# A change to a kernel

A Trainium2 kernel in raw Bass. Each change is traced through the code before it is run; then its result is given, and at the end why.

## The inputs

From the reference program:

~~~python
D_MODEL = 1024
BATCH = 1
SEQ = 512
DEPTH = 1
GRID_W = 64
CTX_LEN = 256
DA_HEADS = 4
DA_HEAD_DIM = 64
DA_V_DIM = 2 * DA_HEAD_DIM
DA_WIDTH = DA_HEADS * DA_V_DIM
HG_HEADS = 4
HG_HEAD_DIM = 128
HG_WIDTH = HG_HEADS * HG_HEAD_DIM
MIX_WIDTH = DA_WIDTH + HG_WIDTH
IN_WIDTH = 3 * DA_WIDTH + 5 * HG_WIDTH
SPLITS = (DA_WIDTH, 2 * DA_WIDTH, 3 * DA_WIDTH, 3 * DA_WIDTH + HG_WIDTH,
          3 * DA_WIDTH + 2 * HG_WIDTH, 3 * DA_WIDTH + 3 * HG_WIDTH, 3 * DA_WIDTH + 4 * HG_WIDTH)
CTX_KV_END = 3 * DA_WIDTH + 3 * HG_WIDTH
CTX_SPLITS = (DA_WIDTH, 2 * DA_WIDTH, 2 * DA_WIDTH + HG_WIDTH, 2 * DA_WIDTH + 2 * HG_WIDTH)
CHUNK = 64
Q_BLOCK = 128
N_EXPERTS = 16
CAPACITY_FACTOR = 2
EXPERT_FF = 1024
ROPE_THETA = 10000.0
NORM_EPS = 1e-6
N_MIXERS = 3
N_LAYERS_A = len(range(0, DEPTH, N_MIXERS))
N_LAYERS_B = len(range(1, DEPTH, N_MIXERS))
N_LAYERS_C = len(range(2, DEPTH, N_MIXERS))
RMS_EPS = 1e-6
D_FF = 4 * D_MODEL
CONV_W = 4
GDN_DK = 128
GDN_DV = 128
def setup_inputs(seed=0):
    out = dict(first_inputs(seed))
    for name, value in second_inputs(seed + 1).items():
        if name != "x":
            out[name + "_2"] = value
    return out
def setup_inputs(seed=0):
    import zlib
    import numpy as np
    out = dict(_drawn_inputs(seed))
    spreads = {}
    factors = {'norm_post_ffn': 3.047,
     'norm_mix_g_2': 3.326,
     'norm_mlp_g_2': 11.962,
     'gdn_o_norm_g_2': 18.12,
     'final_norm_g_2': 7.689}
    for name, (base, spread) in spreads.items():
        noise = np.random.default_rng([zlib.crc32(name.encode()), seed]).standard_normal(out[name].shape)
        drawn = base * np.exp(spread * noise) if base else spread * noise
        out[name] = jnp.asarray(drawn.astype(out[name].dtype))
    for name, factor in factors.items():
        out[name] = (out[name] * factor).astype(out[name].dtype)
    return out
~~~

## The kernel

This version passes the check below. Parts that the changes do not touch are left out, as marked.

~~~python
import math
import numpy as np
import concourse.bass as bass
import concourse.mybir as mybir
F32 = mybir.dt.float32
F32R = mybir.dt.float32r
U8 = mybir.dt.uint8
ALU = mybir.AluOpType
ACT = mybir.ActivationFunctionType
BF16 = mybir.dt.bfloat16
FLOOR = -32768.0
AX = mybir.AxisListType
P = 128
D = 1024
KD = D // P
T = 512
TC = 256
TT = T // P
CT = TC // P
TA = T + TC
AT = TA // P
COLS = 512
GRID_W = 64
HEADS = 4
HD = 64
LAMBDA_INIT = 0.8 - 0.6 * math.exp(0.0)
EPS = 1e-6
EXPERTS = 16
CAP = 2 * T // EXPERTS
FF = 1024
D_FF = 4096
GH = 8
# ... lines 33 to 39 left out
S_ADA, S_IN, S_REST, S_OUT, S_EXP, S_GIN, S_GOUT, S_MLP, S_END = 0, 4, 12, 20, 22, 118, 126, 128, 144
RING = 4
IN_ORDER = (2, 0, 1, 3, 4, 5, 6, 7)
def shape_constants():
    i = np.arange(P)
    ident = np.eye(P, dtype=np.float32)
# ... lines 46 to 52 left out
    after = (i[:, None] > i[None, :]).astype(np.float32)
# ... lines 54 to 69 left out
    both = (up + low)[:half, :-1, :half]
    near = np.concatenate([both, both], axis=0)
# ... lines 72 to 78 left out
def allocate(nc):
# ... lines 80 to 83 left out
    m.ring = place("ring", [P, RING, KD, COLS], 0)
    m.table = place("table", [P, TABLE], 64 * KB)
    m.ident = m.table[:, 0:P]
    m.rot = m.table[:, P:2 * P]
    m.upto = m.table[:, 2 * P:3 * P]
    m.after = m.table[:, 3 * P:4 * P]
# ... lines 90 to 112 left out
    m.eps = place("eps", [P, 1], at)
# ... lines 114 to 117 left out
    def arena(name, shape, kb, dtype=F32):
        size = int(np.prod(shape[1:])) * (1 if dtype == U8 else 4)
        assert kb * KB + size <= 122 * KB + 0, name
        return place(name, shape, work + int(kb * KB), dtype)
    def scratch(name, shape, kb, dtype=F32):
        return place(name, shape, kb * KB, dtype)
    def small(name, shape, at, dtype=F32):
        return place(name, shape, gates + at, dtype)
    m.arena, m.scratch, m.small = arena, scratch, small
    m.bank = nc.alloc_psum_tensor("bank", [P, 8, COLS], F32)
    return m
def slab_source(I, s):
    def cut(w, n, r=0):
        return w[r * D:(r + 1) * D, n * COLS:(n + 1) * COLS].rearrange("(k p) n -> p k n", p=P)
# ... lines 132 to 163 left out
def stream(eng, m, I, first, last, freed=None):
# ... lines 165 to 168 left out
def slab_wait(eng, m, s):
    eng.wait_ge(m.slab_loaded[slot_of(s)], 16 * loads_of(s))
# ... lines 171 to 180 left out
        mm = pe.matmul(out, x, y, start=(start and i == 0), stop=(stop and i == 2))
# ... lines 182 to 189 left out
def modulation(nc, m, I):
# ... lines 191 to 198 left out
    sd = m.arena("sd1", [P, AT], 86.125)
    rstd = m.arena("rstd1", [P, AT], 86.25)
    bank = m.bank
# ... lines 202 to 219 left out
    with nc.Block() as block:
# ... lines 221 to 292 left out
        def _(dve):
# ... lines 294 to 313 left out
            bias = m.vecs[:, V_BADA:V_BADA + 16].rearrange("p (g j) -> p g j", j=4).unsqueeze(3).to_broadcast([P, 4, 4, 2])
# ... lines 315 to 318 left out
def project_in(nc, m, I):
    bank = m.bank
# ... lines 321 to 343 left out
    turns = [u for s in (1, 2) for q in quarters[4 * s:4 * s + 4] for u in q[3][:1]]
# ... lines 345 to 347 left out
    def before(u):
        return max((v for v in range(u) if bank_of[v] == bank_of[u]), default=None)
    lat, ctx = slice(TC, TA), slice(0, TC)
    h_mod, h_hi, h_lo = m.sem("h_modulated"), m.sem("h_hi_ready"), m.sem("h_lo_ready")
    c_mod, c_hi, c_lo = m.sem("hc_modulated"), m.sem("hc_hi_ready"), m.sem("hc_lo_ready")
    w_hi, w_lo = m.sem("in_w_hi_ready"), m.sem("in_w_lo_ready")
# ... lines 354 to 390 left out
    with nc.Block() as block:
# ... lines 392 to 398 left out
        def _(pe):
# ... lines 400 to 405 left out
            for q, (s, i, by_rows, made) in enumerate(quarters):
                pe.wait_ge(w_lo, q + 1)
                hi, lo = [shaped(b, by_rows) for b in bufs[q % NB]]
                for u in made:
                    t0, n, _ = units[u]
                    if before(u) is not None and not (by_rows and i):
                        pe.wait_ge(*emptied(before(u)))
                    if bank_of[u] >= ROT and not (by_rows and i):
                        pe.wait_ge(by_sin, len(turns))
# ... lines 415 to 441 left out
        def _(act):
            def leading(q):
                s, i, by_rows, _ = quarters[q]
                if s > S_IN:
                    slab_wait(act, m, s)
                elif i < 3:
                    act.wait_ge(m.first_part[i], 16)
                else:
                    slab_wait(act, m, s)
                if q >= NB:
                    act.wait_ge(*used(q - NB))
                if q == 12:
                    act.wait_ge(masks_cast, 1)
                act.activation(shaped(bufs[q % NB][0], by_rows), slab_part(m, s, i, by_rows), ACT.Copy).then_inc(w_hi, 1)
            for k in range(KD):
                if k in (2, 4):
                    leading(k // 2 - 1)
                act.activation(m.hT[:, k, ctx], m.hT[:, k, ctx], ACT.Identity,
                               scale=m.a1[:, k, 1:2], bias=m.mod[:, k, 1:2]).then_inc(c_mod, 1)
                act.wait_ge(h_mod, k + 1)
                act.activation(h[0][:, k, lat], m.hT[:, k, lat], ACT.Copy).then_inc(h_hi, 1)
# ... lines 463 to 485 left out
        def _(dve):
            def rest(q):
                s, i, by_rows, _ = quarters[q]
                dve.wait_ge(w_hi, q + 1)
# ... lines 490 to 519 left out
            for k in range(KD):
# ... lines 521 to 523 left out
                dve.tensor_tensor(h[1][:, k, lat], m.hT[:, k, lat], h[0][:, k, lat], ALU.subtract).then_inc(h_lo, 1)
# ... lines 525 to 550 left out
def attention(nc, m, I):
    bank, q, k, v, out = m.bank, m.proj["qT"], m.proj["kT"], m.proj["v"], m.mix_da
# ... lines 553 to 573 left out
    def scores(n, i):
# ... lines 575 to 577 left out
    with nc.Block() as block:
# ... lines 579 to 626 left out
        def _(act):
# ... lines 628 to 633 left out
            for n in range(N + 2):
# ... lines 635 to 645 left out
                if n >= 2:
# ... lines 647 to 649 left out
                    act.activation(out[:, t, h * P:(h + 1) * P], pv, ACT.Copy, scale=ri[:, w, 0:1]).then_inc(pv_out, 1)
        @block.vector
        def _(dve):
            def bias_of(n, i):
                dve.wait_ge(scores_ready, n + 1)
                dve.tensor_reduce(mx[:, n, i:i + 1], scores(n, i), AX.X, ALU.max).then_inc(max_ready, 1)
                dve.wait_ge(max_ready, 2 * n + i + 1)
                dve.tensor_scalar(nb[:, n, i:i + 1], mx[:, n, i:i + 1], -SCALE, None, ALU.mult).then_inc(bias_ready, 1)
            def difference(n):
                dve.wait_ge(exp_ready, 2 * n + 2)
                dve.reciprocal(ri[:, n, :], rs[:, n, :]).then_inc(inv_ready, 1)
# ... lines 661 to 675 left out
def recurrence(nc, m, I):
    bank, q, hv = m.bank, m.proj["hqT"], m.proj["hv"]
    z = (m.proj["zf"], m.proj["zb"])
    kl, qr, S = m.kl, m.qr, m.states
    nL = len(LEVELS)
    H = HEADS
    B = P // 2
    near = m.arena("h_near", [P, H * TT, B], 28)
    spare = [m.scratch("hg_total0", [P, H * TA // 2], 56), m.arena("hg_total1", [P, H * TA // 2], 112)]
    late = [m.arena(f"hg_late{d}", [P, H * TA // 8], 118 + 1.5 * d) for d in range(2)]
    m.rest_rows = m.arena("ada_rows2", [P, 2, COLS], 112)
# ... lines 687 to 693 stand in the diff
    kT = [m.arena(f"hkT{d}", [P, AT, COLS], 32 + 12 * d) for d in range(2)]
    sides = ((1, 0), (0, 1))
    orders = ([0, 1, 2, 3, 4], [1, 0, 5, 4, 3])
# ... lines 697 to 703 stand in the diff
            return late[d][:, at:at + H * TA // 2 ** l]
        src = (z[d][:, :, :].rearrange("p h t -> p (h t)"), spare[d], z[d][:, :, :].rearrange("p h t -> p (h t)"), spare[d])[l]
        return src[:, 0:H * TA // LEVELS[l]]
    def halves(t, L):
        return t[:, :, :].rearrange("p h t -> p (h t)").rearrange("p (n two l) -> p n two l", two=2, l=L)
    def lat_halves(t, L):
        return t[:, :, :].rearrange("p h (n two l) -> p h n two l", two=2, l=L)
    def cut(h):
        return slice(h * P, (h + 1) * P)
    def pair(l):
        b = 2 * (l % 3)
        return bank[:, b:b + 2, :].rearrange("p a n -> p (a n)").rearrange("p (u n) -> p u n", n=B)
    diag_bank = bank[:, 6:8, :].rearrange("p a n -> p (a n)").rearrange("p (u n) -> p u n", n=B)
# ... lines 717 to 721 left out
    k_turned, kT_ready, gain = m.sem("hk_turned"), m.sem("hkT_ready"), m.sem("state_gain")
    state = [m.sem(f"state_ready{d}") for d in range(2)]
    with nc.Block() as block:
        @block.sync
        def _(sp):
            sp.wait_ge(bias_set, 2)
            for g in range(8):
                at = (2 * D + g * COLS)
                q = 32 * (g % 4)
                sp.dma_start(bias[q:q + 1, g // 4, :], I["b_ada"][0:1, at:at + COLS]).then_inc(bias_in, 16)
# ... lines 732 to 735 left out
            sp.dma_start(m.mix_norm_w[:, 0:1], I["da_subln"].rearrange("o p -> p o")).then_inc(weights_in, 16)
            sp.dma_start(m.mix_norm_w[:, 1:2], I["hg_norm"].rearrange("o p -> p o")).then_inc(weights_in, 16)
            stream(sp, m, I, S_REST + 4, S_EXP, lambda s: (rest_done, s - S_REST + 1))
            sp.wait_ge(bias_in, 12 * 16)
            sp.wait_ge(weights_in, 32)
        @block.gpsimd
        def _(pool):
            pool.memset(bias[:, :, :], 0.0).then_inc(bias_set, 1)
            pool.memset(norm[:, :, :], 1.0).then_inc(bias_set, 1)
        @block.vector
        def _(dve):
# ... lines 747 to 753 left out
            def grow_query(d, l, L):
# ... lines 755 to 758 left out
                dve.tensor_tensor(rows, rows, far.to_broadcast([P, H, far.shape[2], L]), ALU.mult).then_inc(q_side[d], 1)
            def grow_key(d, l, L):
# ... lines 761 to 765 left out
                dve.tensor_tensor(rows, rows, far.to_broadcast([P, far.shape[1], L]), ALU.mult).then_inc(k_side[d], 1)
            def read(l):
# ... lines 768 to 770 left out
                mask = m.near_masks[:, l, :].unsqueeze(1).to_broadcast([P, H * TT, B])
                dve.copy_predicated(near[:, :, :], mask, pair(l)).then_inc(read_out, 1)
            for d in range(2):
                dve.tensor_tensor(qr[d][:, :, :], q[:, :, :], z[d][:, :, TC:TA], ALU.mult).then_inc(q_side[d], 1)
# ... lines 775 to 784 left out
                    grow_query(d, l, L)
                if l < cross:
                    read(l)
            dve.wait_ge(rest_done, 8)
            dve.wait_ge(bias_in, 12 * 16)
# ... lines 790 to 795 stand in the diff
                if j == 0:
                    dve.tensor_copy(S[d][:, 0], bank[:, b, :]).then_inc(state[d], 1)
                    continue
                if j == 1:
                    dve.wait_ge(total_ready[d], nL)
                dve.wait_ge(state[d], j)
                for h in range(H):
                    at = h * AT + orders[d][j]
# ... lines 804 to 809 stand in the diff
                qh, kh = sides[d]
                out = pair(l)
                for h in range(H):
                    for c in range(TT):
                        u = h * TT + c
                        if L < B:
                            for i in range(2):
                                at = c * P + i * B
                                mm = pe.matmul(out[i * B:(i + 1) * B, u, :].rearrange("p (n two l) -> p n two l", two=2, l=L)[:, :, qh, :],
                                               kl[d][:, h, TC + at:TC + at + B],
                                               qr[d][:, h, at:at + B].rearrange("p (n two l) -> p n two l", two=2, l=L)[:, :, qh, :],
                                               start=True, stop=True)
                        else:
                            t, s = c * P + qh * B, c * P + kh * B
                            mm = pe.matmul(out[kh * B:(kh + 1) * B, u, :], kl[d][:, h, TC + s:TC + s + B],
                                           qr[d][:, h, t:t + B], start=True, stop=True)
                mm.then_inc(product[d], 1)
            def diagonal():
                for h in range(H):
                    for c in range(TT):
                        for d in range(2):
                            for i in range(2):
                                at = c * P + i * B
                                mm = pe.matmul(diag_bank[i * B:(i + 1) * B, h * TT + c, :], kl[d][:, h, TC + at:TC + at + B],
                                               q[:, h, at:at + B], start=(d == 0), stop=(d == 1), skip_group_check=True)
                mm.then_inc(diag, 1)
            diagonal()
            for l, L in enumerate(LEVELS):
# ... lines 838 to 846 left out
                for j in ((0, 1), (2,), (3,), (4,), (5,), (6,), (7,))[l]:
                    slab_wait(pe, m, S_REST + j)
                    ada_rows(pe, m, 6, m.ring[:, slot_of(S_REST + j)].rearrange("p a b -> p (a b)"), 8, j, 0, 7).then_inc(rest_done, 1)
            for g, (d, c) in enumerate(turns):
# ... lines 851 to 853 left out
                if g >= 4:
                    pe.wait_ge(kT_ready, g - 3)
                for h in range(H):
                    mm = pe.transpose(bank[:, b, cut(h)], kl[d][:, h, cut(c)], m.ident)
                mm.then_inc(k_turned, 1)
            for n, (d, j) in enumerate(gains):
                pe.wait_ge(kT_ready, min(n + 3, len(turns)))
                if n == 0:
# ... lines 862 to 873 stand in the diff
            act.activation(near[:, :, :], diag_bank, ACT.Copy).then_inc(diag_out, 1)
            for t in range(TT):
                for h in range(HEADS):
                    n = t * HEADS + h
                    if n:
                        act.wait_ge(squared, n)
                    act.activation(squares[:, :], m.mix_da[:, t, h * P:(h + 1) * P], ACT.Square, accum_out=m.da_ss[:, t, h:h + 1]).then_inc(squared, 1)
            for d in range(2):
                qh, kh = sides[d]
                act.wait_ge(product[d], nL)
                act.activation(m.scores[kh * B:(kh + 1) * B, :, :].rearrange("p h (c n) -> p (h c) n", n=P)[:, :, qh * B:(qh + 1) * B],
                               pair(cross)[kh * B:(kh + 1) * B], ACT.Copy).then_inc(cross_out, 1)
            for g, (d, c) in enumerate(turns):
                act.wait_ge(k_turned, g + 1)
                if c == orders[d][0]:
                    act.wait_ge(total_ready[d], 4)
                    act.wait_ge(q_side[d], 4)
                act.activation(kT[d][:, c, :], bank[:, 2 + g % 4, :], ACT.Copy).then_inc(kT_ready, 1)
# ... lines 892 to 898 stand in the diff
    n.ready, n.squared, n.rooted, n.inverse, n.gated, n.added = [
        m.sem(f"{tag}_{s}") for s in ("ready", "squared", "rooted", "inverse", "gated", "added")]
    n.summed = m.sem(f"{tag}_summed")
    n.squared2, n.rooted2, n.inverse2, n.scaled, n.scaled_act, n.turned = [
        m.sem(f"{tag}_{s}") for s in ("squared2", "rooted2", "inverse2", "scaled", "scaled_act", "turned")]
# ... lines 904 to 913 left out
    def act_first(act, t):
        for i in range(2):
            act.wait_ge(n.ready, 2 * t + i + 1)
            act.activation(xn[:, t, cols(i)], bank[:, 2 * t + i, :], ACT.Square, accum_out=st[:, i, t:t + 1]).then_inc(n.squared, 1)
        act.wait_ge(n.summed, t + 1)
        act.activation(st[:, 3, t:t + 1], st[:, 2, t:t + 1], ACT.Sqrt, bias=m.eps[:, :], scale=1.0 / D).then_inc(n.rooted, 1)
    def act_second(act, t):
# ... lines 921 to 923 left out
        act.activation(st[:, 6, t:t + 1], st[:, 5, t:t + 1], ACT.Sqrt, bias=m.eps[:, :], scale=1.0 / D).then_inc(n.rooted2, 1)
        if weight is None:
            src, dst = part(t, 1)
            act.wait_ge(n.inverse2, t + 1)
            act.activation(dst, src, ACT.Copy, scale=st[:, 7, t:t + 1]).then_inc(n.scaled_act, 1)
    def dve_gate(dve, t):
        for i in range(2):
            dve.wait_ge(n.squared, 2 * t + i + 1)
            if i:
                dve.tensor_tensor(st[:, 2, t:t + 1], st[:, 0, t:t + 1], st[:, 1, t:t + 1], ALU.add).then_inc(n.summed, 1)
            dve.tensor_tensor(gated(t)[:, cols(i)], bank[:, 2 * t + i, :], gate[:, cols(i)], ALU.mult).then_inc(n.gated, 1)
    def dve_add(dve, t):
# ... lines 936 to 939 left out
        dve.wait_ge(n.rooted, t + 1)
        dve.reciprocal(st[:, 4, t:t + 1], st[:, 3, t:t + 1]).then_inc(n.inverse, 1)
        dve.wait_ge(n.inverse, t + 1)
        dve.wait_ge(n.gated, 2 * t + 2)
        dve.scalar_tensor_tensor(out=x[:, t, :], in0=gated(t), scalar=st[:, 4, t:t + 1], in1=x[:, t, :],
                                 op0=ALU.mult, op1=ALU.add).then_inc(n.added, 1)
    def dve_second(dve, t):
        dve.wait_ge(n.rooted2, t + 1)
        dve.reciprocal(st[:, 7, t:t + 1], st[:, 6, t:t + 1]).then_inc(n.inverse2, 1)
# ... lines 949 to 966 left out
    bank = m.bank
# ... lines 968 to 986 left out
        mm = product3(pe, m.bank[:, u, cols], (w[0][:, k, :], w[1][:, k, :]), (h[0][:, k, cols], h[1][:, k, cols]),
                      k == 0, k == KD - 1)
    return mm
def mix_and_project(nc, m, I):
    bank, hv, hg, da = m.bank, m.proj["hv"], m.proj["hg"], m.mix_da
    sq = m.arena("mix_square", [P, 2, COLS], 24)
    sel = m.cos.rearrange("p (g n) -> p g n", g=4)
# ... lines 994 to 1011 stand in the diff
    m.router_in = m.sem("router_in")
    m.x_kept = m.sem("x2_kept")
    m.w_router = m.arena("w_router", [P, KD, 32], 117)
    fold = m.arena("fold_groups", [P, EXPERTS], 102.5)
    partial = m.arena("logit_parts", [P, 2, P], 103)
    zeroed, fold_ready, parts_ready, parts_out = [m.sem(f"router_{n}") for n in ("zeroed", "fold", "parts", "parts_out")]
    gated = m.arena("out1_gated", [P, 2, D], 94)
    st = m.arena("out1_stats", [P, 8, TT], 102)
    n = norm_steps(m, "out1", m.x, m.xn2, st, m.gate1, lambda t: gated[:, t % 2, :], quarters=True)
# ... lines 1021 to 1023 left out
    def weight(half, g):
        return m.ring[:, (S_OUT + half) % RING, 4 * g:4 * g + 4, :]
# ... lines 1026 to 1029 left out
    with nc.Block() as block:
        @block.sync
        def _(sp):
# ... lines 1033 to 1039 left out
            sp.wait_ge(gated_out, TT)
# ... lines 1041 to 1053 left out
        def _(pe):
            def turn_mix(t):
                pe.wait_ge(gated_out, t + 1)
# ... lines 1057 to 1065 left out
            def product_hi(t, half):
# ... lines 1067 to 1069 left out
                pe.wait_ge(w_hi_out, 2 * half + 2)
                for k in range(KD):
                    pe.matmul(out, m.mixT[:, k, cols], w_hi[:, half, k, :], start=(k == 0), stop=False)
                pe.wait_ge(mix_lo, 2 * t + 2)
                for k in range(KD):
                    pe.matmul(out, a_lo[:, t % 2, k, :], w_hi[:, half, k, :], start=False, stop=False)
            def product_lo(t, half):
                out = bank[:, 2 * t + half, :]
                cols = slice(t * P, (t + 1) * P)
                pe.wait_ge(w_lo_out, 2 * half + 2)
# ... lines 1080 to 1082 left out
            def logits(t):
# ... lines 1084 to 1087 left out
                for k in range(KD):
                    g = 32 * (k % 4)
                    mm = pe.matmul(bank[g:g + 32, 1, t * P:(t + 1) * P], m.w_router[:, k, :], m.h2T[:, k, t * P:(t + 1) * P],
                                   start=(k < 4), stop=(k >= 4), skip_group_check=True)
                mm.then_inc(parts_ready, 1)
            def folded(t):
                pe.wait_ge(parts_out, t + 1)
                if t == 0:
                    pe.wait_ge(fold_ready, 1)
                pe.matmul(bank[:, 0, t * EXPERTS:(t + 1) * EXPERTS], partial[:, t % 2, :], fold[:, :], start=True, stop=True)
            for c in range(TT):
# ... lines 1099 to 1109 stand in the diff
            pe.wait_ge(gated_out, 2)
            product_hi(0, 0)
            product_hi(0, 1)
            turn_mix(1)
            product_lo(0, 0)
# ... lines 1115 to 1118 left out
            for b in range(2):
                for j in range(4):
                    mm = pe.transpose(bank[:, 6 + b, j * P:(j + 1) * P],
                                      m.rest_rows[:, b, :].rearrange("p (q j) -> p j q", j=4)[:, j, :], m.ident)
            mm.then_inc(cols_ready, 1)
            pe.wait_ge(gated_out, TT)
# ... lines 1125 to 1142 left out
        def _(act):
            def leading(half, g):
                if g == 0:
                    slab_wait(act, m, S_OUT + half)
                act.activation(w_hi[:, half, 4 * g:4 * g + 4, :], weight(half, g), ACT.Copy,
                               scale=m.mix_w[:, 4 * g:4 * g + 1]).then_inc(w_hi_out, 1)
            def mix_leading(t):
                for i in range(2):
                    act.wait_ge(mix_turned, 2 * t + i + 1)
                    act.activation(m.mixT[:, 4 * i:4 * i + 4, t * P:(t + 1) * P], turned_half(t, i), ACT.Copy).then_inc(mix_hi, 1)
# ... lines 1153 to 1155 left out
            def take(t):
                act.wait_ge(n.turned, 2 * t + 1)
                if t == 0:
                    act.wait_ge(a2_ready, 1)
                for k in range(4):
                    ins = act.activation(m.h2T[:, k, t * P:(t + 1) * P], bank[:, 2 * t, k * P:(k + 1) * P], ACT.Identity,
                                         scale=m.a2[:, k:k + 1], bias=m.mod[:, 16 + k, 0:1])
                ins.then_inc(h_act, 1)
# ... lines 1164 to 1171 stand in the diff
                    act.wait_ge(summed, c - 1)
                act.activation(sq[:, c % 2, :], bank[:, c, :], ACT.Square).then_inc(squared, 1)
# ... lines 1174 to 1191 stand in the diff
            for t in range(TT):
                if t + 1 < TT:
                    mix_leading(t + 1)
                if t == 0:
                    gate_rows(1, m.gate2[:, :])
# ... lines 1197 to 1205 left out
        def _(dve):
            def rest(half, g):
                dve.wait_ge(w_hi_out, 2 * half + g + 1)
                dve.scalar_tensor_tensor(out=weight_lo(half)[:, 4 * g:4 * g + 4, :], in0=weight(half, g), scalar=m.mix_w[:, 4 * g:4 * g + 1],
                                         in1=w_hi[:, half, 4 * g:4 * g + 4, :], op0=ALU.mult, op1=ALU.subtract).then_inc(w_lo_out, 1)
# ... lines 1211 to 1214 left out
                                      ALU.subtract).then_inc(mix_lo, 1)
            def take(t):
                dve.wait_ge(n.turned, 2 * t + 2)
                for k in range(4, KD):
# ... lines 1219 to 1231 stand in the diff
            def finish(c):
                dve.wait_ge(rooted, c + 1)
                dve.reciprocal(rstd[:, c, 0:HEADS], sd[:, c, 0:HEADS]).then_inc(inverse, 1)
                dve.wait_ge(inverse, c + 1)
                for h in range(HEADS):
                    cut = slice(h * P, (h + 1) * P)
# ... lines 1238 to 1249 stand in the diff
            rest(0, 1)
            rest(1, 0)
            rest(1, 1)
            mix_rest(1)
            finish(2)
            finish(3)
            dve.wait_ge(o_ready, TT)
            dve.tensor_reduce(fold[:, :], m.ident.rearrange("p (g n) -> p n g", g=4)[:, 0:EXPERTS, :], AX.X, ALU.add).then_inc(fold_ready, 1)
# ... lines 1258 to 1280 left out
def route(nc, m, I):
    bank = m.bank
# ... lines 1283 to 1300 left out
    with nc.Block() as block:
# ... lines 1302 to 1322 left out
        def _(dve):
# ... lines 1324 to 1327 left out
            dve.tensor_tensor(lg[:, :, :], raw, st[:, 0, :].unsqueeze(2).to_broadcast([P, TT, E]), ALU.subtract).then_inc(logit_less, 1)
# ... lines 1329 to 1331 left out
            dve.tensor_tensor(aff[:, :, :], ex[:, :, :], st[:, 2, :].unsqueeze(2).to_broadcast([P, TT, E]), ALU.mult).then_inc(aff_ready, 1)
# ... lines 1333 to 1342 left out
def output_norms(m, done):
    bank, x, xn = m.bank, m.x, m.xn3
# ... lines 1345 to 1357 left out
    w_hi, w_lo = m.sem("gdn_ahead_hi"), m.sem("gdn_ahead_lo")
# ... lines 1359 to 1364 left out
    def leading(act, q):
        act.activation(shaped(m.gdn_ahead[q][0], False), slab_part(m, S_GIN, q, False), ACT.Copy).then_inc(w_hi, 1)
    def rest(dve, q):
        hi, lo = [shaped(b, False) for b in m.gdn_ahead[q]]
        dve.wait_ge(w_hi, q + 1)
        dve.tensor_tensor(lo, slab_part(m, S_GIN, q, False), hi, ALU.subtract).then_inc(w_lo, 1)
    def first_act(act):
        act.activation(unused[:, :], m.eps[:, :], ACT.Sqrt).then_inc(roots_in, 1)
        slab_wait(act, m, S_GIN)
# ... lines 1374 to 1446 left out
def experts(nc, m, I):
    bank = m.bank
    H = CAP
# ... lines 1450 to 1473 left out
    summed = m.sem("expert_sum_added")
# ... lines 1475 to 1481 left out
    with nc.Block() as block:
# ... lines 1483 to 1490 left out
        def _(pe):
            def gather(i):
                pe.wait_ge(onehot_ready, i + 1)
                if i >= 2:
                    pe.wait_ge(summed, NS * (i - 1))
# ... lines 1496 to 1506 left out
            def up_product(e, name, b, part_ready, ready):
                for r in range(2):
                    s = at[name, e, r]
                    slab_wait(pe, m, s)
# ... lines 1511 to 1521 left out
            def down_product(e):
# ... lines 1523 to 1525 left out
                for r in range(2):
                    s = at["d", e, r]
                    slab_wait(pe, m, s)
# ... lines 1529 to 1572 left out
        def _(act):
            def take_in(i):
                act.wait_ge(gathered, i + 1)
                for k in range(4):
                    ins = act.activation(xin[:, k, :], bank[:, 0, k * P:(k + 1) * P], ACT.Identity,
                                         scale=m.a2[:, k:k + 1], bias=m.mod[:, 16 + k, 0:1])
# ... lines 1579 to 1664 left out
def gdn_project(nc, m, I):
    bank = m.bank
# ... lines 1667 to 1680 left out
    w_hi, w_lo = m.sem("gdn_w_hi_ready"), m.sem("gdn_w_lo_ready")
# ... lines 1682 to 1690 left out
    with nc.Block() as block:
# ... lines 1692 to 1701 left out
        def _(pe):
            def both(k, cols):
# ... lines 1704 to 1787 left out
        def _(act):
            def leading(q):
                slab_wait(act, m, S_GIN + q // 4)
                if q >= AHEAD + NB:
                    act.wait_ge(used, q - NB + 1)
                act.activation(shaped(bufs[q % NB][0], q >= QKV), slab_part(m, S_GIN + q // 4, q % 4, q >= QKV),
                               ACT.Copy).then_inc(w_hi, 1)
# ... lines 1795 to 1834 left out
def gdn_pairs(nc, m, I):
    bank = m.bank
    B = P // 2
# ... lines 1838 to 1842 left out
    inverse = m.arena("gdn_inv_length", [P, TT, GH], 120.375)
# ... lines 1844 to 1864 left out
    squared, k_out, v_out, summed, rooted = [m.sem(f"gdn_{n}") for n in ("squared", "k_out", "v_out", "sums", "rooted")]
# ... lines 1866 to 1886 left out
    with nc.Block() as block:
# ... lines 1888 to 1992 left out
        def _(dve):
# ... lines 1994 to 2024 left out
            for p in range(NP):
# ... lines 2026 to 2038 left out
                for h in range(4):
                    cut = slice(h * P, (h + 1) * P)
# ... lines 2041 to 2053 left out
def gdn_inverse(nc, m, I):
    bank = m.bank
    B = P // 2
# ... lines 2057 to 2059 left out
    w_in, sig, gated = m.sem("gdn_norm_w_in"), m.sem("gdn_gate_sig_ready"), m.sem("gdn_gated")
    X = m.arena("inv_X", [P, 2, 2, G, B], 112)
    masks = m.arena("inv_masks", [P, len(LEVELS), B], 120.5, U8)
    ident, upper = m.inv_ident, m.inv_upper
# ... lines 2064 to 2213 left out
def gdn_scan(nc, m, I):
    bank = m.bank
    NB = TT * 2
    S = m.arena("gdn_state", [P, 2, COLS], 112)
# ... lines 2218 to 2220 left out
    ks_ready, r_ready, new_ready, new_out, late_ready, qs_ready, o_ready, ds_ready, oi_ready, o_out, s_ready = [
# ... lines 2222 to 2224 left out
    def cut(h):
        return slice(h * P, (h + 1) * P)
    with nc.Block() as block:
# ... lines 2228 to 2264 left out
        def _(act):
            act.activation(unused[:, :], m.eps[:, :], ACT.Sqrt)
            for c in range(TT):
# ... lines 2268 to 2278 left out
                for g in range(2 if c else 0):
# ... lines 2280 to 2282 left out
                    for h in range(4):
                        ins = act.activation(oi[:, g, cut(h)], bank[:, 2 + g, cut(h)], ACT.Copy,
                                             scale=m.decays[:, 0, c, 4 * g + h:4 * g + h + 1])
# ... lines 2286 to 2335 left out
def gate_steps(m):
# ... lines 2337 to 2339 left out
    sd = m.arena("gdn_o_sd", [P, TT, GH], 120.5)
    rstd = m.arena("gdn_o_rstd", [P, TT, GH], 121)
    n = Shared()
    n.squared, n.added, n.summed, n.rooted, n.inverse, n.scaled, n.done = [
        m.sem(f"gdn_gate_{s}") for s in ("squared", "added", "summed", "rooted", "inverse", "scaled", "done")]
# ... lines 2345 to 2361 left out
    def act_scale(act, t):
        act.wait_ge(n.inverse, t + 1)
        for h in range(GH):
            cut = slice(h * P, (h + 1) * P)
# ... lines 2366 to 2373 left out
def gdn_project_out(nc, m, I):
    bank = m.bank
# ... lines 2376 to 2386 left out
    w_hi, w_lo = m.sem("mlp_ahead_hi"), m.sem("mlp_ahead_lo")
# ... lines 2388 to 2400 left out
    with nc.Block() as block:
# ... lines 2402 to 2469 left out
        def _(act):
# ... lines 2471 to 2476 left out
            def ahead(q):
                act.wait_ge(raw_in[q], 16)
                act.activation(shaped(m.mlp_bufs[q][0], False), raw[q][:, :, :], ACT.Copy).then_inc(w_hi, 1)
# ... lines 2480 to 2505 left out
        def _(dve):
# ... lines 2507 to 2516 left out
            def ahead(q):
                hi, lo = [shaped(b, False) for b in m.mlp_bufs[q]]
                dve.wait_ge(w_hi, q + 1)
# ... lines 2520 to 2553 left out
def mlp(nc, m, I, out):
    bank, x = m.bank, m.x
# ... lines 2556 to 2567 left out
    w_hi, w_lo = m.sem("mlp_w_hi_ready"), m.sem("mlp_w_lo_ready")
    used = m.sem("mlp_w_used")
    relu, squared = m.sem("mlp_relu_ready"), m.sem("mlp_squared")
    up_hi, up_lo = m.sem("up_hi_ready"), m.sem("up_lo_ready")
    added = m.sem("mlp_added")
    w_in, sums, roots, inverse = m.sem("final_w_in"), m.sem("final_sums"), m.sem("final_roots"), m.sem("final_inverse")
# ... lines 2574 to 2576 left out
        return sum(n is None for _, _, _, n in quarters[:q])
    with nc.Block() as block:
# ... lines 2579 to 2612 left out
        def _(act):
            def leading(q):
                s, i, _, n = quarters[q]
                slab_wait(act, m, s)
                act.wait_ge(used, q - NB + 1)
                act.activation(shaped(bufs[q % NB][0], n is not None), slab_part(m, s, i, n is not None), ACT.Copy).then_inc(w_hi, 1)
            for q, (s, i, g, n) in enumerate(quarters):
                if n is None:
                    u = ups(q)
                    act.wait_ge(used, q + 1)
                    if u >= 2:
                        act.wait_ge(squared, u - 1)
# ... lines 2625 to 2627 left out
                if n is None:
                    act.wait_ge(squared, u + 1)
                    act.activation(up[0][:, u % KD, :], sq[:, u % 2, :], ACT.Copy).then_inc(up_hi, 1)
            for t in range(TT):
# ... lines 2632 to 2638 left out
                act.activation(st[:, 1, t:t + 1], st[:, 0, t:t + 1], ACT.Sqrt, bias=m.eps[:, :], scale=1.0 / D).then_inc(roots, 1)
        @block.gpsimd
        def _(pool):
            for u in range(GROUPS * KD):
# ... lines 2643 to 2645 left out
                pool.tensor_tensor(sq[:, u % 2, :], r[:, u % 2, :], r[:, u % 2, :], ALU.mult).then_inc(squared, 1)
        @block.vector
        def _(dve):
            def rest(q):
                s, i, _, n = quarters[q]
                dve.wait_ge(w_hi, q + 1 - AHEAD)
# ... lines 2652 to 2666 left out
            for t in range(TT):
                dve.wait_ge(roots, t + 1)
                dve.reciprocal(st[:, 2, t:t + 1], st[:, 1, t:t + 1]).then_inc(inverse, 1)
                dve.wait_ge(inverse, t + 1)
# ... lines 2671 to 2682 left out
        mm = pe.matmul(m.bank[q:q + 32, b + g // 4, :], m.silu_c[:, k, :], w[:, g * COLS:(g + 1) * COLS],
                       start=(k == first), stop=(k == last), skip_group_check=True)
# ... lines 2685 to 2692 left out
def build(nc, I, out, stop=None, dump=None):
# ... lines 2694 to 2705 left out
    m.mix_da = m.arena("mix_da", [P, TT, COLS], 84)
    m.scores = m.arena("scores", [P, HEADS, T], 16)
    m.da_ss = m.arena("da_ss", [P, TT, HEADS], 121.5)
    m.mix_w = m.arena("mix_w", [P, 2 * HEADS], 121.75)
    m.states = (m.arena("states0", [P, 5, COLS], 92), m.arena("states1", [P, 5, COLS], 102))
    m.kl = (m.scratch("hk0", [P, HEADS, TA], 32), m.scratch("hk1", [P, HEADS, TA], 44))
    m.qr = (m.arena("hqr0", [P, HEADS, T], 0), m.arena("hqr1", [P, HEADS, T], 8))
# ... lines 2713 to 2732 left out
    m.negA = m.scratch("gdn_negA", [P, NB, 4, P], 0)
    m.inv = m.scratch("gdn_inv", [P, NB, 4, P], 16)
    m.rates = m.small("rates", [P, TT, 2 * GH], 0)
    m.beta = m.small("beta", [P, TT, GH], 256)
    m.neg_beta = m.small("neg_beta", [P, TT, GH], 384)
    m.neg_beta_decay = m.small("neg_beta_decay", [P, TT, GH], 512)
    m.g = m.small("g_log", [P, TT, GH], 640)
    m.decays = m.small("decays", [P, 3, TT, GH], 768)
    m.q_eps = m.small("q_eps", [P, TT, GH], 1152)
    m.xn4 = m.arena("xn4", [P, TT, D], 80)
    held = []
    def sem(name):
        held.append(nc.alloc_semaphore(name))
        return held[-1]
    m.sem = sem
    for stage in STAGES:
        stage(nc, m, I)
        if stage in RELEASE:
            nc.clear_and_free_semaphores(held)
            nc.all_engine_barrier()
            held.clear()
        if stop == stage.__name__:
            dump(nc, m)
            return
    mlp(nc, m, I, out)
STAGES = [modulation, project_in, attention,
# ... lines 2759 to 2765 stand in the diff
        "mlp_w2_2", "gdn_w_in_2", "gdn_conv_w_2", "gdn_a_log_2", "gdn_dt_bias_2", "gdn_o_norm_g_2", "gdn_w_out_2",
        "final_norm_g_2"]
def kernel(**inputs):
    import concourse.bacc as bacc
    from concourse.bass_utils import run_bass_kernel_spmd
# ... lines 2771 to 2773 left out
    I = {name: nc.dram_tensor(name, a.shape, mybir.dt.from_np(a.dtype), kind="ExternalInput").ap()
         for name, a in arrays.items()}
# ... lines 2776 to 2779 left out
~~~

## The check

Each version is built for the chip and then run in the instruction-level simulator with its race detector on. The run must end, and the outputs must be finite and agree with the reference within bounds. A version can fail by a data race, a semaphore race, a deadlock, NaN or inf, wrong values, a read of memory that it has not written, or a refusal by the build. The simulator fills memory that was never written with NaN and refuses most reads of bytes that still belong to an earlier tile.

## Change 1, to the kernel above

~~~diff
--- before.py
+++ after.py
@@ -687,7 +687,6 @@
     bias = m.small("ada_bias_rows", [P, 2, COLS], 4 * KB)
     norm = m.arena("ada_norm_rows", [P, 2, COLS], 24)
     rest_done, weights_in = m.sem("rest_done"), m.sem("mix_weights_in")
-    m.mix_norm_w = m.small("mix_norm_w", [P, 2], 0)
     squares = m.arena("da_square", [P, P], 121)
     squared = m.sem("da_squared")
     bias_set, bias_in, bias_added = m.sem("ada_bias_set"), m.sem("ada_bias_in"), m.sem("ada_bias_added")
@@ -697,7 +696,15 @@
     turns = [(d, c) for d in range(2) for c in orders[d]]
     gains = [(d, j) for d in range(2) for j in range(len(orders[d]))]
     cross = nL - 1
-    gain_bank = (0, 1, 6, 7, 4, 5, 2, 3, 0, 1)
+    gain_bank = (0, 1, 6, 7, 4, 5, 6, 7, 4, 5)
+    scores_out = m.sem("h_scores_out")
+    m.mix_norm_w = m.small("mix_norm_w", [P, 2], 0)
+    da, w = m.mix_da, m.mix_norm_w
+    da_sd = m.small("da_sd", [P, TT * HEADS], 64)
+    da_rstd = m.small("da_rstd", [P, TT * HEADS], 128)
+    w_hi = m.scratch("out_w_hi", [P, 2, KD, COLS], 32, F32R)
+    m.out_w_hi, m.out_w_hi_ready = w_hi, m.sem("out_w_hi_ready")
+    mix_w_ready, da_rooted, da_inverse = m.sem("mix_w_ready"), m.sem("mix_da_rooted"), m.sem("mix_da_inverse")
     def total(d, l):
         if l >= 4:
             at = H * TA // 8 - H * TA // 2 ** (l - 1)
@@ -790,6 +797,9 @@
             dve.tensor_tensor(m.rest_rows[:, :, :], bank[:, 6:8, :], bias[:, :, :], ALU.add).then_inc(bias_added, 1)
             dve.wait_ge(bias_added, 1)
             dve.tensor_tensor(m.rest_rows[:, :, :], m.rest_rows[:, :, :], norm[:, :, :], ALU.mult).then_inc(bias_added, 1)
+            dve.wait_ge(weights_in, 32)
+            dve.tensor_scalar(m.mix_w[:, 0:HEADS], w[:, 0:1].to_broadcast([P, HEADS]), 1.0 - LAMBDA_INIT, None, ALU.mult).then_inc(mix_w_ready, 1)
+            dve.tensor_copy(m.mix_w[:, HEADS:2 * HEADS], w[:, 1:2].to_broadcast([P, HEADS])).then_inc(mix_w_ready, 1)
             for n, (d, j) in enumerate(gains):
                 dve.wait_ge(gain, n + 1)
                 b = gain_bank[n]
@@ -804,6 +814,11 @@
                     ins = dve.scalar_tensor_tensor(out=S[d][:, j, cut(h)], in0=S[d][:, j - 1, cut(h)], scalar=total(d, nL)[:, at:at + 1],
                                                    in1=bank[:, b, cut(h)], op0=ALU.mult, op1=ALU.add)
                 ins.then_inc(state[d], 1)
+            dve.wait_ge(da_rooted, 1)
+            dve.reciprocal(da_rstd[:, :], da_sd[:, :]).then_inc(da_inverse, 1)
+            dve.wait_ge(da_inverse, 1)
+            both = da[:, :, :].rearrange("p t (h v) -> p (t h) v", v=P)
+            dve.tensor_tensor(both, both, da_rstd[:, :].unsqueeze(2).to_broadcast([P, TT * HEADS, P]), ALU.mult)
         @block.tensor
         def _(pe):
             def levels(l, L, d):
@@ -862,12 +877,22 @@
                     pe.wait_ge(cross_out, 2)
                 if n == 2:
                     pe.wait_ge(bias_added, 1)
-                if n >= 8:
-                    pe.wait_ge(state[0], n - 7)
+                if n >= 6:
+                    before, held = gains[n - 4]
+                    pe.wait_ge(state[before], held + 1)
                 c = orders[d][j]
                 for h in range(H):
                     mm = pe.matmul(bank[:, gain_bank[n], cut(h)], kT[d][:, c, cut(h)], hv[:, c, cut(h)], start=True, stop=True)
                 mm.then_inc(gain, 1)
+            pe.wait_ge(scores_out, 2)
+            pe.wait_ge(kT_ready, len(turns))
+            for c in range(TT):
+                pe.wait_ge(state[0], c + 2)
+                for h in range(H):
+                    pe.matmul(bank[:, c, cut(h)], m.scores[:, h, cut(c)], hv[:, CT + c, cut(h)], start=True, stop=False,
+                              skip_group_check=True)
+                    pe.matmul(bank[:, c, cut(h)], qr[0][:, h, cut(c)], S[0][:, 1 + c, cut(h)], start=False, stop=False,
+                              skip_group_check=True)
         @block.scalar
         def _(act):
             act.wait_ge(diag, 1)
@@ -892,7 +917,15 @@
             act.wait_ge(read_out, cross)
             for i in range(2):
                 act.activation(m.scores[i * B:(i + 1) * B, :, :].rearrange("p h (c n) -> p (h c) n", n=P)[:, :, i * B:(i + 1) * B],
-                               near[i * B:(i + 1) * B], ACT.Copy)
+                               near[i * B:(i + 1) * B], ACT.Copy).then_inc(scores_out, 1)
+            act.wait_ge(squared, TT * HEADS)
+            act.activation(da_sd[:, :], m.da_ss[:, :, :].rearrange("p t h -> p (t h)"), ACT.Sqrt, bias=m.eps[:, :],
+                           scale=1.0 / P).then_inc(da_rooted, 1)
+            act.wait_ge(mix_w_ready, 2)
+            slab_wait(act, m, S_OUT)
+            for g in range(2):
+                act.activation(w_hi[:, 0, 4 * g:4 * g + 4, :], m.ring[:, S_OUT % RING, 4 * g:4 * g + 4, :], ACT.Copy,
+                               scale=m.mix_w[:, 4 * g:4 * g + 1]).then_inc(m.out_w_hi_ready, 1)
 def norm_steps(m, tag, x, xn, st, gate=None, gated=None, weight=None, quarters=False):
     bank = m.bank
     n = Shared()
@@ -994,18 +1027,15 @@
     sel_ready, gates_ready, gates_out, cols_ready, quarter_in = [
         m.sem(f"rest_{n}") for n in ("sel_ready", "gates", "gates_out", "cols", "quarter_in")]
     mod_ready, a2_ready = m.sem("rest_mod"), m.sem("a2_ready")
-    sd = m.arena("mix_sd", [P, TT + 1, TT * HEADS], 120)
+    sd = m.arena("mix_sd", [P, TT, HEADS], 120)
     ss = m.arena("mix_ss", [P, TT, HEADS], 120.5)
-    rstd = m.arena("mix_rstd", [P, TT + 1, TT * HEADS], 121)
-    o_ready, squared, summed, rooted, inverse, gated_out, da_scaled = [
-        m.sem(f"mix_{n}") for n in ("o_ready", "squared", "summed", "rooted", "inverse", "gated", "da_scaled")]
-    da_rooted, da_inverse = m.sem("mix_da_rooted"), m.sem("mix_da_inverse")
-    mix_w_ready = m.sem("mix_w_ready")
-    w = m.mix_norm_w
-    w_hi = m.scratch("out_w_hi", [P, 2, KD, COLS], 32, F32R)
+    rstd = m.arena("mix_rstd", [P, TT, HEADS], 121)
+    o_ready, squared, summed, rooted, inverse, gated_out = [
+        m.sem(f"mix_{n}") for n in ("o_ready", "squared", "summed", "rooted", "inverse", "gated")]
+    w_hi = m.out_w_hi
     w_lo = m.scratch("out_w_lo", [P, 2, KD, COLS], 0, F32R)
     a_lo = m.arena("mixT_lo", [P, 2, KD, P], 104, F32R)
-    w_hi_out, w_lo_out = m.sem("out_w_hi_ready"), m.sem("out_w_lo_ready")
+    w_hi_out, w_lo_out = m.out_w_hi_ready, m.sem("out_w_lo_ready")
     mix_turned, mix_hi, mix_lo = m.sem("mix_turned"), m.sem("mixT_hi_ready"), m.sem("mixT_lo_ready")
     turn_bank = (4, 4, 4, 6)
     x_in = m.sem("x_again")
@@ -1099,11 +1129,9 @@
                 lat = slice(c * P, (c + 1) * P)
                 for h in range(HEADS):
                     cut = slice(h * P, (h + 1) * P)
-                    pe.matmul(bank[:, c, cut], m.scores[:, h, lat], hv[:, CT + c, cut], start=True, stop=False)
-                    pe.matmul(bank[:, c, cut], m.qr[0][:, h, lat], m.states[0][:, 1 + c, cut], start=False, stop=False)
-                    mm = pe.matmul(bank[:, c, cut], m.qr[1][:, h, lat], m.states[1][:, 1 + TT - 1 - c, cut], start=False, stop=True)
+                    mm = pe.matmul(bank[:, c, cut], m.qr[1][:, h, lat], m.states[1][:, 1 + TT - 1 - c, cut], start=False, stop=True,
+                                   skip_group_check=True)
                 mm.then_inc(o_ready, 1)
-            pe.wait_ge(da_scaled, 1)
             turn_mix(0)
             pe.wait_ge(sel_ready, 1)
             gates(0)
@@ -1164,8 +1192,6 @@
             def take_parts(t):
                 act.wait_ge(parts_ready, t + 1)
                 act.activation(partial[:, t % 2, :], bank[:, 1, t * P:(t + 1) * P], ACT.Copy).then_inc(parts_out, 1)
-            act.activation(sd[:, TT, :], m.da_ss[:, :, :].rearrange("p t h -> p (t h)"), ACT.Sqrt, bias=m.eps[:, :],
-                           scale=1.0 / P).then_inc(da_rooted, 1)
             def square(c):
                 act.wait_ge(o_ready, c + 1)
                 if c >= 2:
@@ -1174,18 +1200,15 @@
             def root(c):
                 act.wait_ge(summed, c + 1)
                 act.activation(sd[:, c, 0:HEADS], ss[:, c, :], ACT.Sqrt, bias=m.eps[:, :], scale=1.0 / P).then_inc(rooted, 1)
-            act.wait_ge(mix_w_ready, 2)
-            leading(0, 0)
             square(0)
-            leading(0, 1)
             square(1)
             root(0)
+            root(1)
+            square(2)
+            square(3)
+            mix_leading(0)
             leading(1, 0)
-            square(2)
-            root(1)
-            square(3)
             root(2)
-            mix_leading(0)
             root(3)
             leading(1, 1)
             gate_rows(0, m.gate1[:, :])
@@ -1219,13 +1242,6 @@
                     ins = dve.tensor_scalar(m.h2T[:, k, t * P:(t + 1) * P], bank[:, 2 * t + 1, (k - 4) * P:(k - 3) * P],
                                             m.a2[:, k:k + 1], m.mod[:, 16 + k, 0:1], ALU.mult, ALU.add)
                 ins.then_inc(h_dve, 1)
-            dve.tensor_scalar(m.mix_w[:, 0:HEADS], w[:, 0:1].to_broadcast([P, HEADS]), 1.0 - LAMBDA_INIT, None, ALU.mult).then_inc(mix_w_ready, 1)
-            dve.tensor_copy(m.mix_w[:, HEADS:2 * HEADS], w[:, 1:2].to_broadcast([P, HEADS])).then_inc(mix_w_ready, 1)
-            dve.wait_ge(da_rooted, 1)
-            dve.reciprocal(rstd[:, TT, :], sd[:, TT, :]).then_inc(da_inverse, 1)
-            dve.wait_ge(da_inverse, 1)
-            both = da[:, :, :].rearrange("p t (h v) -> p (t h) v", v=P)
-            dve.tensor_tensor(both, both, rstd[:, TT, :].unsqueeze(2).to_broadcast([P, TT * HEADS, P]), ALU.mult).then_inc(da_scaled, 1)
             def total_squares(c):
                 dve.wait_ge(squared, c + 1)
                 dve.tensor_reduce(ss[:, c, :], heads(sq[:, c % 2, :]), AX.X, ALU.add).then_inc(summed, 1)
@@ -1238,12 +1254,12 @@
                     ins = dve.scalar_tensor_tensor(out=hg[:, c, cut], in0=bank[:, c, cut], scalar=rstd[:, c, h:h + 1], in1=hg[:, c, cut],
                                                    op0=ALU.mult, op1=ALU.mult)
                 ins.then_inc(gated_out, 1)
+            dve.tensor_copy(sel, m.ident.rearrange("p (g n) -> p g n", g=4)[:, :, 0:1].to_broadcast([P, 4, P])).then_inc(sel_ready, 1)
             total_squares(0)
             total_squares(1)
             finish(0)
+            finish(1)
             total_squares(2)
-            finish(1)
-            dve.tensor_copy(sel, m.ident.rearrange("p (g n) -> p g n", g=4)[:, :, 0:1].to_broadcast([P, 4, P])).then_inc(sel_ready, 1)
             total_squares(3)
             mix_rest(0)
             rest(0, 0)
@@ -2759,7 +2775,7 @@
           recurrence, mix_and_project, route,
           experts, gdn_project, gdn_pairs, gdn_inverse, gdn_scan,
           gdn_project_out]
-RELEASE = (recurrence, gdn_project, gdn_inverse)
+RELEASE = (mix_and_project, gdn_project, gdn_inverse)
 USED = ["x", "c", "ctx", "c_ctx", "w_ada", "b_ada", "norm_pre_mix", "norm_post_mix", "norm_pre_ffn", "norm_post_ffn",
         "w_in", "da_lambda_q1", "da_lambda_k1", "da_lambda_q2", "da_lambda_k2", "da_subln", "hg_lower_bound",
         "hg_norm", "w_out", "w_router", "w_gate", "w_up", "w_down", "norm_mix_g_2", "norm_mlp_g_2", "mlp_w1_2",
~~~

### Trace

1. The diff, hunk by hunk.
   - `m.mix_norm_w` moves a few lines down, still `small` at 0.
   - `gain_bank` becomes (0,1,6,7,4,5,6,7,4,5). New in `recurrence` are `scores_out`, `da_sd` (small, 64), `da_rstd` (small, 128), `w_hi` (scratch, 32 KB) and the semaphores for the early mix weights and the DA norm.
   - DVE in `recurrence` gains the `m.mix_w` writes, and later the reciprocal and scaling of `mix_da`.
   - PE in `recurrence` gets a new bank-reuse wait for n >= 6, then the first two of three output matmuls per head into banks 0 to 3.
   - ACT in `recurrence` increments `scores_out`, takes the DA root, and writes half 0 of `w_hi`.
   - `mix_and_project` loses those pieces. Its `sd` and `rstd` shrink, and PE keeps only the third matmul with `start=False`.
   - ACT and DVE orders in the mix stage change, and the `da_scaled` wait goes.
   - `RELEASE` replaces `recurrence` by `mix_and_project`.

2. Gain banks. Does each gain matmul find its bank free? `gains` gives n=0..4 for d=0 and n=5..9 for d=1.
   - n=0 uses bank 0 after `cross_out` 2. `LEVELS` has 7 entries by the printed tuple, so `pair(6)` is banks 0 and 1, read by then.
   - n=2 and n=3 use banks 6 and 7 after `bias_added` 1.
   - n=4 uses bank 4 and waits `kT_ready` 7. The last transpose there is g=6, its seventh copy. n=5 uses bank 5 with `kT_ready` 8, and g=7 is the eighth.
   - n=6 waits for `gains[2]`=(0,2), so `state[0]` >= 3. n=7 waits `state[0]` >= 4, n=8 `state[0]` >= 5, and n=9 `gains[5]`=(1,0), so `state[1]` >= 1. Each matches the previous reader of the same bank. DVE reaches those increments with gains n-4 and earlier only, so there is no cycle.

3. Early output matmuls, ordering. Bank 0 was read by DVE at (0,0) and bank 1 at (0,1); c=0 waits `state[0]` >= 2, which covers both. Banks 2 and 3 were last read by ACT at g=8 and g=9, and `pe.wait_ge(kT_ready, len(turns))` asks for 10. `S[0][:, 1 + c]` is written at j=1+c, whose increment brings `state[0]` to c+2: 2 for c=0, 4 for c=2, 5 for c=3. The near blocks of `m.scores` are covered by `scores_out` 2 and the cross blocks by `cross_out` 2. Nothing races here.

4. Early output matmuls, accumulation. Is the sum still whole when the third matmul comes a stage later? The printed order for c=0 in bank 0 is:
   - h=0: `start=True` on columns 0 to 127, then `start=False` on the same columns.
   - h=1: `start=True` on columns 128 to 255, then `start=False`.
   - h=2 and h=3 the same at 256 and 384.
   - In `mix_and_project`: `start=False, stop=True` on h=0, 1, 2, 3.

   The Trainium skill's PSUM page states that a first matmul clears the has_written bits of the whole 2 KiB bank on the quadrants it writes, and that a matmul without the flag overwrites where the bit is clear. All these outputs cover 128 partitions, so all four quadrants are involved, and a bank is exactly the four heads' 512 columns.

5. Running the bits for bank 0. After both h=0 matmuls, columns 0-127 are set. The h=1 start clears all 512 columns and sets 128-255. The h=2 start clears again and sets 256-383. The h=3 start clears again and sets 384-511. At the end of `recurrence` only the columns of h=3 are set; the data of h=0, 1, 2 is intact but its bits are clear.

   The mix stage's matmul for h=0 therefore replaces the local and forward partial sum by `qr[1]` times `states[1]` alone. Heads 1 and 2 go the same way; head 3 adds. Banks 1, 2 and 3 repeat the pattern for c=1, 2, 3. In the old code all three matmuls of one head ran before the next head's start, so a cleared bit never mattered. `skip_group_check=True` drops the check that could object; it changes no bit.

6. Does other code in the file dodge this in a way that would hold here too? `diagonal()` finishes both d for a column block before the next block starts, with i=0 and i=1 in different quadrants. `logits` puts k%4 in separate quadrants and closes k>=4 before the next t. Neither leaves a group open across a later start in its own bank and quadrant. The new code does.

7. `w_hi` in `recurrence`. Half 0 takes 32 to 48 KB, over `hk0` (32 to 44) and part of `hk1` (44 to 56). Could kl still be read? ACT has passed `k_turned` 10, `product[d]` nL and `diag`, so PE's reads of kl are complete. The total scratch at 56 KB lies beyond. The slab source is ring slot 0 (20 % 4), at 0 to 16 KB, guarded by `slab_wait`. `m.mix_w` is guarded by `mix_w_ready` 2. Closed.

8. DA norm. `da_sd` is 64 bytes at 64 and `da_rstd` 64 bytes at 128, adjacent without overlap and clear of `mix_norm_w` (8 bytes at 0) and of the bias rows at 4 KB. The square root waits `squared` 16, the reciprocal waits `da_rooted`, and the multiply waits `da_inverse`. The scaling ends inside the recurrence block, before PE's `turn_mix(0)` in the next one.

9. Mix-stage orders. `w_hi_out` now starts at 2, and `leading(1,0)`, `leading(1,1)` bring 3 and 4, matching `2 * half + g + 1`. ACT's root(0), root(1) need `summed` 1 and 2, which DVE gives before `finish(0)`. `square(2)` and `square(3)` need `summed` 1 and 2. `mix_leading(0)` needs `finish(0)`, already possible. root(2) and root(3) need `summed` 3 and 4, given before DVE's `mix_rest(0)`. No cycle appears.

10. `RELEASE`. Keeping `out_w_hi_ready` alive over the stage boundary needs the release moved. The later users of `m.x_kept`, now cleared after the mix stage, are on omitted lines, and the semaphore total cannot be formed; neither is settled here.

11. Weighing. Step 5 is certain on every schedule, since PE writes in program order: heads 0, 1 and 2 of the gated recurrence lose two of three terms in all 512 rows. The RMS norm that follows rescales the remainder to unit size, so the error stays of the size of the values, enters `mixT`, the router and everything later. The numbers stay finite. The forecast is a run that ends with wrong outputs; the release of `x_kept` is a lesser, unproven risk.

Verdict before the run: it gives wrong values (chance of passing: 4 in 100).

### Result

The version failed with a semaphore race.

~~~text
SemaphoreRace: Pool (I-4817) clears semaphore 216:x2_kept from 64 to 0 but is not ordered after these increments of it, which may then land after it:
  SP (I-4128) (incremented it to 16)
  SP (I-4130) (incremented it to 32)
  SP (I-4132) (incremented it to 48)
  SP (I-4140) (incremented it to 64)
~~~

## Trying a fix

Pool's clear of `x2_kept` from 64 to 0 is the release that `RELEASE = (mix_and_project, ...)` places after the mix stage. SP's four increments, 16 to 64, are asynchronous DMA completions; their wait is likely in a later stage, so nothing orders the clear after them. The original release after `recurrence` preceded this semaphore's allocation. Only `out_w_hi_ready` has to outlive that release, with its count of 2. Restoring `recurrence` and allocating that one semaphore outside `held` supplies both; waiting for `x_kept` before the clear would still erase counts that later stages likely await. The fault of trace step 5 stands behind it: each head's `start=True` clears the other open heads' bits in the bank. Only h=0 may start; h=1, 2 and 3 then overwrite on clear bits.

~~~diff
--- before.py
+++ after.py
@@ -704,5 +704,5 @@
     da_rstd = m.small("da_rstd", [P, TT * HEADS], 128)
     w_hi = m.scratch("out_w_hi", [P, 2, KD, COLS], 32, F32R)
-    m.out_w_hi, m.out_w_hi_ready = w_hi, m.sem("out_w_hi_ready")
+    m.out_w_hi = w_hi
     mix_w_ready, da_rooted, da_inverse = m.sem("mix_w_ready"), m.sem("mix_da_rooted"), m.sem("mix_da_inverse")
     def total(d, l):
@@ -890,5 +890,5 @@
                 pe.wait_ge(state[0], c + 2)
                 for h in range(H):
-                    pe.matmul(bank[:, c, cut(h)], m.scores[:, h, cut(c)], hv[:, CT + c, cut(h)], start=True, stop=False,
+                    pe.matmul(bank[:, c, cut(h)], m.scores[:, h, cut(c)], hv[:, CT + c, cut(h)], start=(h == 0), stop=False,
                               skip_group_check=True)
                     pe.matmul(bank[:, c, cut(h)], qr[0][:, h, cut(c)], S[0][:, 1 + c, cut(h)], start=False, stop=False,
@@ -2762,4 +2762,5 @@
         return held[-1]
     m.sem = sem
+    m.out_w_hi_ready = nc.alloc_semaphore("out_w_hi_ready")
     for stage in STAGES:
         stage(nc, m, I)
@@ -2776,5 +2777,5 @@
           experts, gdn_project, gdn_pairs, gdn_inverse, gdn_scan,
           gdn_project_out]
-RELEASE = (mix_and_project, gdn_project, gdn_inverse)
+RELEASE = (recurrence, gdn_project, gdn_inverse)
 USED = ["x", "c", "ctx", "c_ctx", "w_ada", "b_ada", "norm_pre_mix", "norm_post_mix", "norm_pre_ffn", "norm_post_ffn",
         "w_in", "da_lambda_q1", "da_lambda_k1", "da_lambda_q2", "da_lambda_k2", "da_subln", "hg_lower_bound",
~~~

The release again precedes every semaphore of the mix stage, and `out_w_hi_ready` keeps 2 and climbs to 4, so its waits need no new counts. It costs one semaphore that is never freed, a small risk in the late stages. In each bank, h=0 clears all four quadrants once and the third matmuls add to whole sums. What remains is memory reused on left-out lines by the early `w_hi`, `da_sd` or banks 0 to 3. A pass is likelier than not. Chance of passing: 77 in 100.

The patched version passed the check.

The run confirms that the patched version passes, though it was not run on a chip. The patch cures both faults. The `start=(h == 0)` hunk was not tested alone, so its need rests on the bank rule. It gives up the single release after the mix stage and leaves one semaphore never freed. That `x_kept` is awaited in a later stage was a guess at left-out lines. No other printed place needs mending.

## Why change 1 failed

The deciding rule comes from the message: a clear must be ordered after every earlier increment of its semaphore. `m.sem` appends each semaphore to `held`, and `nc.clear_and_free_semaphores(held)` runs after each stage in `RELEASE`. Before the change the next release after the mix stage was the one after `gdn_project`; the likely protection is a wait in a stage between, on lines not printed.

The second fault has its own rule, from the Trainium skill's PSUM page: a start clears the bits of the whole bank on the quadrants it writes, so of groups that are open there at the same time only the first may carry it.

On a chip, the DMA page of the Trainium skill says that each participating engine's increment lands only after its data. A late one would dirty a freed semaphore, and a later wait for the full count would not be met by increments that landed before the clear.

The trace in hindsight. Step 10 had the place and left it: "neither is settled here". Step 11 then called the release "a lesser, unproven risk". Step 10 asked only about the later users of `m.x_kept`, not which wait orders the clear after its last increment. `m.x_kept` is created in `mix_and_project` and stored on `m`, which points to a handoff to later stages. Step 10 was also false in saying that keeping `out_w_hi_ready` alive needs the release moved: the patch allocates that one semaphore outside `held` and leaves the release after `recurrence`.

Steps 4 and 5 found the second fault by the bank rule. The message stopped the first run, so wrong values were never seen, and the patched version mends both faults at once. The ranking erred by putting a value fault, which shows at the final comparison, ahead of a race caught at the clear.

To carry over. When a change moves a bulk clear of semaphores, list every semaphore held at the new point and find, for each, what orders the clear after its last increment, first for those handed to a later stage and raised by DMAs.
